# A change to a kernel

A Trainium2 kernel in Tile for eight cores. Each change is traced through the code before it is run; then its result is given, and at the end why.

## The inputs

From the reference program:

~~~python
D_MODEL = 1024
BATCH = 1
SEQ = 1024
DEPTH = 1
CTX_LEN = 256
GRID_W = 64
D_RNN = 1024
N_LRU_BLOCKS = 16
LRU_BLOCK = D_RNN // N_LRU_BLOCKS
CONV_W = 4
LRU_C = 8.0
N_HEADS = 16
HEAD_DIM = 64
D_NA = N_HEADS * HEAD_DIM
WIN_R = 8
WIN_C = 16
QBLK_C = 16
KBLK_C = 32
ROPE_BASE = 10000.0
N_EXPERTS = 16
D_EXPERT = 2048
EC_CAPACITY = 2
IN_SIZES = (D_RNN, D_RNN, D_NA, D_NA, D_NA, D_MODEL, D_MODEL)
N_IN = sum(IN_SIZES)
EPS = 1e-6
NEG_INF = -1e30
kernel_name = 'hybrid_rglru_natten_ecmoe_dit_layer'
_drawn_inputs = setup_float32
def setup_float32(seed: int = 0) -> dict:
    key = jax.random.key(0)
    ks = jax.random.split(key, 24)
    f32 = jnp.float32
    def nrm(k, shape, fan_in):
        return jax.random.normal(k, shape, f32) * (fan_in ** -0.5)
    def small(k, shape):
        return 0.02 * jax.random.normal(k, shape, f32)
    u = jax.random.uniform(ks[14], (DEPTH, 2, D_RNN), f32, minval=0.9, maxval=0.999)
    p = u ** (1.0 / LRU_C)
    lam = jnp.log(p) - jnp.log1p(-p)
    return {
        'x': jax.random.normal(ks[0], (BATCH, SEQ, D_MODEL), f32),
        'c': jax.random.normal(ks[1], (BATCH, D_MODEL), f32),
        'ctx': jax.random.normal(ks[2], (BATCH, CTX_LEN, D_MODEL), f32),
        'c_ctx': jax.random.normal(ks[3], (D_MODEL,), f32),
        'w_mod': nrm(ks[4], (DEPTH, D_MODEL, 6 * D_MODEL), D_MODEL),
        'b_mod': small(ks[5], (DEPTH, 6 * D_MODEL)),
        'w_in': nrm(ks[6], (DEPTH, D_MODEL, N_IN), D_MODEL),
        'b_in': small(ks[7], (DEPTH, N_IN)),
        'conv_w': nrm(ks[8], (DEPTH, CONV_W, D_RNN), CONV_W),
        'conv_b': small(ks[9], (DEPTH, D_RNN)),
        'lru_wa': nrm(ks[10], (DEPTH, 2, N_LRU_BLOCKS, LRU_BLOCK, LRU_BLOCK), LRU_BLOCK),
        'lru_ba': small(ks[11], (DEPTH, 2, D_RNN)),
        'lru_wi': nrm(ks[12], (DEPTH, 2, N_LRU_BLOCKS, LRU_BLOCK, LRU_BLOCK), LRU_BLOCK),
        'lru_bi': small(ks[13], (DEPTH, 2, D_RNN)),
        'lru_lambda': lam,
        'na_rpb': 0.1 * jax.random.normal(ks[15], (DEPTH, N_HEADS, 2 * WIN_R - 1, 2 * WIN_C - 1), f32),
        'w_proj_rnn': nrm(ks[16], (DEPTH, D_RNN, D_MODEL), D_RNN),
        'w_proj_na': nrm(ks[17], (DEPTH, D_NA, D_MODEL), D_NA),
        'w_out': nrm(ks[18], (DEPTH, D_MODEL, D_MODEL), D_MODEL),
        'w_router': nrm(ks[19], (DEPTH, D_MODEL, N_EXPERTS), D_MODEL),
        'w_exp_gate': nrm(ks[20], (DEPTH, N_EXPERTS, D_MODEL, D_EXPERT), D_MODEL),
        'w_exp_up': nrm(ks[21], (DEPTH, N_EXPERTS, D_MODEL, D_EXPERT), D_MODEL),
        'w_exp_down': nrm(ks[22], (DEPTH, N_EXPERTS, D_EXPERT, D_MODEL), D_EXPERT),
        'final_norm': 1.0 + small(ks[23], (D_MODEL,)),
    }
def setup_float32(seed=0):
    import zlib
    import numpy as np
    out = dict(_drawn_inputs(seed))
    spreads = {}
    factors = {'lru_ba': 22.211, 'lru_bi': 8.0, 'na_rpb': 23.407, 'final_norm': 8.725}
    for name, (base, spread) in spreads.items():
        noise = np.random.default_rng([zlib.crc32(name.encode()), seed]).standard_normal(out[name].shape)
        drawn = base * np.exp(spread * noise) if base else spread * noise
        out[name] = __import__('jax').numpy.asarray(drawn.astype(out[name].dtype))
    for name, factor in factors.items():
        out[name] = (out[name] * factor).astype(out[name].dtype)
    return out
def setup_inputs():
    return {k: jnp.asarray(v).astype(jnp.bfloat16) for k, v in setup_float32(0).items()}
~~~

## The kernel

This version passes the check below. Parts that the changes do not touch are left out, as marked.

~~~python
from contextlib import ExitStack
import ml_dtypes
import numpy as np
import concourse.bass as bass
from concourse import mybir
from concourse.kernels.custom_comms.mesh import (
    tile_mesh_allgather_device,
    tile_mesh_alltoall_device,
    tile_mesh_reducescatter_device,
)
F32 = mybir.dt.float32
BF16 = mybir.dt.bfloat16
AF = mybir.ActivationFunctionType
ALU = mybir.AluOpType
AX = mybir.AxisListType
GROUPS = [list(range(8))]
KS = (0, 8, 24, 32)
TY = (0, 1, 1, 2)
ALL3 = ("core_a", "core_b", "hbm")
def input_shard_spec():
    return {
        "conv_w": (None, None, ALL3),
        "conv_b": (None, ALL3),
        "lru_wa": (None, None, ALL3, None, None),
        "lru_ba": (None, None, ALL3),
        "lru_wi": (None, None, ALL3, None, None),
        "lru_bi": (None, None, ALL3),
        "lru_lambda": (None, None, ALL3),
        "na_rpb": (None, ALL3, None, None),
        "w_exp_gate": (None, ALL3, None, None),
        "w_exp_up": (None, ALL3, None, None),
        "w_exp_down": (None, ALL3, None, None),
    }
def _tables():
    bf = ml_dtypes.bfloat16
    ident = np.eye(128, dtype=np.float32)
    rot = np.zeros((128, 128), np.float32)
    for g in range(4):
        for i in range(16):
            rot[g * 32 + 16 + i, g * 32 + i] = -1.0
            rot[g * 32 + i, g * 32 + 16 + i] = 1.0
    tri = (np.arange(128)[:, None] < np.arange(128)[None, :]).astype(np.float32)
    cst = np.concatenate([ident, rot, tri], axis=1).astype(bf)
    t = np.arange(1024)
    inv = 10000.0 ** (-np.arange(16, dtype=np.float64) / 16)
    ang = np.zeros((64, 1024))
# ... lines 47 to 74 left out
def kernel(tc, ins, outs):
    nc = tc.nc
    V, S, G, T, SP = nc.vector, nc.scalar, nc.gpsimd, nc.tensor, nc.sync
# ... lines 78 to 84 left out
    rpb_d = nc.dram_tensor("rpb_pad", [1, 1088], BF16)
    tw_d = nc.dram_tensor("tw_scr", [16, 3 * 38 * 32], BF16)
    xg_d = nc.dram_tensor("xg_scr", [1024, 1024], BF16)
    def mms(out_ap, pairs):
        n = len(pairs)
        for i, (l, r) in enumerate(pairs):
            T.matmul(out_ap, lhsT=l, rhs=r, start=(i == 0), stop=(i == n - 1))
# ... lines 92 to 96 left out
    ):
        def psS(name="psS"):
            return PS.tile([128, 2, 512], F32, name=name, tag="S", bufs=2)
        def psM(shape, dt=F32, name="psM"):
            return PS.tile(shape, dt, name=name, tag="mm", bufs=3)
        def ps1(shape, dt=F32, name="ps1"):
            return PS.tile(shape, dt, name=name, tag="sm", bufs=1)
        def flat(ap):
            return ap.rearrange("p a b -> p (a b)")
        cnt = [0]
        def at(kb, shape, dt=BF16, name="t", bufs=None):
            cnt[0] += 1
            kw = {} if bufs is None else {"bufs": bufs, "tag": name}
            nm = f"{name}_{cnt[0]}" if bufs is None else name
            return M.tile(shape, dt, name=nm, offset=int(kb * 1024), **kw)
        SLOTS = [8 * i for i in range(8)] + [98 + 8 * i for i in range(5)] + [64 + 8 * i for i in range(4)]
        def warm(n):
            pw_ = ps1([128, 384], name="warm")
            for _ in range(n):
                T.matmul(pw_[:], lhsT=ident, rhs=cst[:], start=True, stop=True)
        def slot(i):
            return at(SLOTS[i], [128, 8, 512], name="w")
        cst = K.tile([128, 384], BF16, name="cst")
# ... lines 120 to 122 left out
        prm = K.tile([128, 24], F32, name="prm")
        prm2 = K.tile([128, 6], F32, name="prm2")
        mod1 = K.tile([128, 8, 4], F32, name="mod1")
        mod2 = K.tile([128, 8, 4], F32, name="mod2")
        yrT = K.tile([128, 8, 128], BF16, name="yrT")
        ynT = K.tile([128, 8, 128], BF16, name="ynT")
        sgT = K.tile([128, 8, 256], BF16, name="sgT")
        wrt = K.tile([128, 8, 16], BF16, name="wrt")
        ones = K.tile([128, 128], BF16, name="ones")
        V.memset(ones[:], 1.0)
        if True:
            prmb = K.tile([128, 24], BF16, name="prmb")
            prmm = K.tile([128, 6], BF16, name="prmm")
            ccb = K.tile([128, 8, 2], BF16, name="ccb")
# ... lines 137 to 159 left out
            epst = K.tile([128, 1], F32, name="epst")
            V.memset(epst[:], 1e-6)
            def xload(i):
                src = ins["x"][0, i * 128:(i + 1) * 128, :] if i < 8 else ins["ctx"][0, (i - 8) * 128:(i - 7) * 128, :]
                SP.dma_start(out=xraw[i][:], in_=src)
            for i in range(4):
# ... lines 166 to 184 left out
            def wload(s):
                SP.dma_start(out=win[:, :, s, :], in_=winv[:, :, s, bass.ds(pid * 128, 128)])
            wload(1)
            for g in range(2):
                ps_ = slice(64 * g, 64 * g + 64)
                SP.dma_start(out=lw[ps_, 0:2, 64 * g:64 * g + 64], in_=ins["lru_wa"][0, :, g].rearrange("d i j -> i d j"))
                SP.dma_start(out=lw[ps_, 2:4, 64 * g:64 * g + 64], in_=ins["lru_wi"][0, :, g].rearrange("d i j -> i d j"))
# ... lines 192 to 202 left out
            for half in range(2):
                for ty in range(3):
                    off = 1216 * ty + 32 * (4 if half == 0 else 0)
                    for h in range(2):
                        src = bass.AP(tw_d, off + 480 * h, [[32, 8], [3648, 16], [1, 384]])
# ... lines 208 to 219 left out
            def eload(key, t_):
                e, part, a, b = key
                if part == "d":
                    src = ins["w_exp_down"][0, e].rearrange("(k p) d -> p k d", p=128)[:, 8 * b:8 * b + 8, 512 * a:512 * a + 512]
                else:
                    nm = "w_exp_gate" if part == "g" else "w_exp_up"
                    src = ins[nm][0, e].rearrange("(j p) f -> p j f", p=128)[:, :, 512 * a:512 * a + 512]
                SP.dma_start(out=t_[:], in_=src)
                echunks[key] = t_
# ... lines 229 to 234 left out
            CSLOT = [6, 7] + list(range(8, 17)) + list(range(0, 6)) + [6, 7] + list(range(8, 13))
            def loadc(lo, hi, tok=None):
                for n in range(lo, hi):
                    t_ = slot(CSLOT[n])
                    if tok is not None:
                        G.tensor_copy(out=t_[0:1, 0, 0:1], in_=tok)
                    eload(order[n], t_)
            loadc(0, 2)
            ss = K.tile([128, 10], F32, name="ss")
            rs = K.tile([128, 10], F32, name="rs")
            sd = K.tile([128, 10], F32, name="sd")
            def stat(i):
                junk = at(118 + 2 * (i % 2), [128, 1024], name=f"junk{i % 2}", bufs=1)
                if i % 2 == 0 or i == 9:
                    S.activation(out=junk[:], in_=xraw[i][:], func=AF.Square, accum_out=ss[:, i:i + 1])
                else:
                    V.tensor_tensor_reduce(
                        out=junk[:], in0=xraw[i][:], in1=xraw[i][:], scale=1.0, scalar=0.0,
                        op0=ALU.mult, op1=ALU.add, accum_out=ss[:, i:i + 1],
                    )
            xhs = {}
            def scl(g):
                i = 2 * g
                S.activation(out=sd[:, i:i + 2], in_=ss[:, i:i + 2], func=AF.Sqrt, scale=1.0 / 1024, bias=epst[:])
                V.reciprocal(out=rs[:, i:i + 2], in_=sd[:, i:i + 2])
                for q_, eng in ((0, V), (1, V)):
                    xh = at(167, [128, 1024], name="xh", bufs=4)
                    eng.tensor_scalar(out=xh[:], in0=xraw[i + q_][:], scalar1=rs[:, i + q_:i + q_ + 1], scalar2=None, op0=ALU.mult)
                    xhs[i + q_] = xh
            def turn(g):
                for i in (2 * g, 2 * g + 1):
                    pt = psM([128, 8, 128], BF16, name="pt")
                    for j in range(8):
                        T.transpose(pt[:, j, :], xhs[i][:, j * 128:(j + 1) * 128], ident)
                    dst = xT[:, :, i * 128:(i + 1) * 128] if i < 8 else cT[:, :, (i - 8) * 128:(i - 7) * 128]
                    if i % 2 == 0:
                        V.tensor_copy(out=dst, in_=pt[:])
                    else:
                        S.copy(out=dst, in_=pt[:])
            cth = K.tile([128, 16], F32, name="cth")
            ccf = ccb[:].rearrange("p j v -> p (j v)")
            S.activation(out=cth[:], in_=ccf, func=AF.Tanh, scale=0.5)
            sqd = K.tile([128, 1], F32, name="sqd")
            S.activation(out=sqd[:], in_=epst[:], func=AF.Sqrt)
            V.scalar_tensor_tensor(out=cth[:], in0=cth[:], scalar=1.0, in1=ccf, op0=ALU.add, op1=ALU.mult)
            cs = K.tile([128, 8, 2], BF16, name="cs")
            V.tensor_scalar(out=cs[:].rearrange("p j v -> p (j v)"), in0=cth[:], scalar1=0.5, scalar2=None, op0=ALU.mult)
            V.tensor_copy(out=prm2[:], in_=prmm[:])
            for t in range(7):
# ... lines 284 to 290 left out
                if t == 4:
                    mine1 = K.tile([128, 4], F32, name="mine1")
                    pm = ps1([128, 4], name="pm")
                    for s in range(2):
                        mms(pm[:, 2 * s:2 * s + 2], [(wm[:, j, s, :], cs[:, j, :]) for j in range(8)])
                    for s in range(2):
                        S.activation(out=mine1[:, 2 * s:2 * s + 2], in_=pm[:, 2 * s:2 * s + 2], func=AF.Identity, bias=prm2[:, s:s + 1])
                    tile_mesh_allgather_device(tc, mod1[:], mine1[:], "R p f -> S p R f", replica_groups=GROUPS)
            V.tensor_scalar(out=mod1[:, :, 2:4], in0=mod1[:, :, 2:4], scalar1=1.0, scalar2=None, op0=ALU.add)
            for j in range(8):
                if j in (1, 5):
                    G.tensor_scalar(out=xT[:, j, :], in0=xT[:, j, :], scalar1=mod1[:, j, 2:3], scalar2=mod1[:, j, 0:1], op0=ALU.mult, op1=ALU.add)
                elif j == 3:
                    S.activation(out=xT[:, j, :], in_=xT[:, j, :], func=AF.Identity, scale=mod1[:, j, 2:3], bias=mod1[:, j, 0:1])
                else:
                    V.tensor_scalar(out=xT[:, j, :], in0=xT[:, j, :], scalar1=mod1[:, j, 2:3], scalar2=mod1[:, j, 0:1], op0=ALU.mult, op1=ALU.add)
            for j in range(8):
                if j % 2 == 0:
                    S.activation(out=cT[:, j, :], in_=cT[:, j, :], func=AF.Identity, scale=mod1[:, j, 3:4], bias=mod1[:, j, 1:2])
                else:
                    V.tensor_scalar(out=cT[:, j, :], in0=cT[:, j, :], scalar1=mod1[:, j, 3:4], scalar2=mod1[:, j, 1:2], op0=ALU.mult, op1=ALU.add)
            V.tensor_copy(out=prm[:, 0:18], in_=prmb[:, 0:18])
            def zmm(ps_ap, s, src, c0, n):
                mms(ps_ap, [(win[:, j, s, :], src[:, j, c0:c0 + n]) for j in range(8)])
            hb = K.tile([128, 4], F32, name="hb")
            sp4 = K.tile([128, 2], F32, name="sp4")
            nsp4 = K.tile([128, 2], F32, name="nsp4")
            bq = K.tile([128, 1], F32, name="bq")
# ... lines 319 to 336 left out
            kTr = kT[:].rearrange("p (r c) -> p r c", c=64)
            sg = at(187, [128, 8, 256], name="sg")
            hbg = K.tile([128, 2], F32, name="hbg")
            V.tensor_scalar(out=hbg[:], in0=prm[:, 5:7], scalar1=0.5, scalar2=None, op0=ALU.mult)
            yrnn = at(193, [128, 8, 128], name="yrnn")
            gts = {}
            def zev(s, src, c0, n, dst, scale=None, bias_=None, act=False):
                p = psM([128, n], name="pz")
                zmm(p[:], s, src, c0, n)
                if s == 1 or act:
                    kw = {} if scale is None else {"scale": scale}
                    S.activation(out=dst, in_=p[:], func=AF.Identity, bias=prm[:, s:s + 1] if bias_ is None else bias_, **kw)
                elif scale is None:
                    V.tensor_scalar(out=dst, in0=p[:], scalar1=prm[:, s:s + 1], scalar2=None, op0=ALU.add)
                else:
                    V.tensor_scalar(out=dst, in0=p[:], scalar1=prm[:, s:s + 1], scalar2=scale, op0=ALU.add, op1=ALU.mult)
            def qk_a(which, c):
                nat = at(167, [128, 512], name="nat", bufs=2)
                if which == 0:
                    zev(2, xT, 512 * c, 512, nat[:], 0.125, bq[:], act=True)
                else:
                    zev(3, xT, 512 * c, 512, nat[:])
                return nat
            def qk_b(which, c, nat):
                m1 = at(169, [128, 512], name="m1", bufs=2)
                m2 = at(171, [128, 512], name="m2", bufs=2)
                cs_ = slice(512 * c, 512 * c + 512)
                p2 = psM([128, 512], name="prot")
                T.matmul(p2[:], lhsT=rotm, rhs=nat[:], start=True, stop=True)
                V.tensor_tensor(out=m1[:], in0=nat[:], in1=trig[:, cs_], op=ALU.mult)
                V.tensor_tensor(out=m2[:], in0=p2[:], in1=trig[:, 1024 + 512 * c:1536 + 512 * c], op=ALU.mult)
                if which == 0:
                    for h in range(2):
                        hp = slice(64 * h, 64 * h + 64)
                        V.tensor_tensor(
                            out=qz[h][hp, c, :, ::-1, ::-1], in0=m1[hp].rearrange("p (r j c) -> p j r c", j=4, c=16),
                            in1=m2[hp].rearrange("p (r j c) -> p j r c", j=4, c=16), op=ALU.add,
                        )
                else:
                    V.tensor_tensor(out=kT[:, cs_], in0=m1[:], in1=m2[:], op=ALU.add)
            def conv(src, s0, d0, n):
                p = psM([128, n], name="pconv")
                mms(p[:], [(dg[:, k, :], src[:, s0 + k:s0 + k + n]) for k in range(4)])
                V.tensor_scalar(out=xc[:, d0:d0 + n], in0=p[:], scalar1=prm[:, 11:12], scalar2=None, op0=ALU.add)
            def lgate(gi, d):
                g_ = at((110, 105)[gi], [128, 1280], F32 if gi == 0 else BF16, name=f"gt{gi}", bufs=2)
                p = psS("pgate")
                p2 = psM([128, 256], name="pgate2")
                for c in range(2):
                    T.matmul(p[:, c, :], lhsT=lw[:, gi * 2 + d, :], rhs=xc[:, 256 * d + 512 * c:256 * d + 512 * c + 512], start=True, stop=True)
                T.matmul(p2[:], lhsT=lw[:, gi * 2 + d, :], rhs=xc[:, 256 * d + 1024:256 * d + 1280], start=True, stop=True)
                S.activation(out=g_[:, 0:1024], in_=flat(p[:]), func=AF.Tanh, scale=0.5, bias=hb[:, gi * 2 + d:gi * 2 + d + 1])
                S.activation(out=g_[:, 1024:1280], in_=p2[:], func=AF.Tanh, scale=0.5, bias=hb[:, gi * 2 + d:gi * 2 + d + 1])
                gts[d, gi] = g_
            def coef(d):
                a_ = at(120, [128, 1280], F32, name="a_", bufs=2)
                th = at(130, [128, 1280], name="th", bufs=2)
                S.activation(out=a_[:], in_=gts[d, 0][:], func=AF.Exp, scale=nsp4[:, d:d + 1], bias=nsp4[:, d:d + 1])
                S.activation(out=th[:], in_=gts[d, 0][:], func=AF.Tanh, scale=sp4[:, d:d + 1], bias=sp4[:, d:d + 1])
                G.tensor_tensor(out=gts[d, 0][:], in0=a_[:], in1=a_[:], op=ALU.mult)
                gts[d, 2], gts[d, 3] = a_, th
            def igate(d):
                V.scalar_tensor_tensor(out=gts[d, 1][:], in0=gts[d, 1][:], scalar=1.0, in1=xc[:, 256 * d:256 * d + 1280], op0=ALU.add, op1=ALU.mult)
# ... lines 400 to 402 left out
            mine2 = K.tile([128, 4], F32, name="mine2")
            pm2 = ps1([128, 4], name="pm2")
            for q_, s in enumerate((2, 3, 4, 5)):
                mms(pm2[:, q_:q_ + 1], [(wm[:, j, s, :], cs[:, j, 0:1]) for j in range(8)])
            V.tensor_tensor(out=mine2[:], in0=pm2[:], in1=prm2[:, 2:6], op=ALU.add)
            V.tensor_scalar(out=mine2[:, 2:3], in0=mine2[:, 2:3], scalar1=1.0, scalar2=None, op0=ALU.add)
            tile_mesh_allgather_device(tc, mod2[:], mine2[:], "R p f -> S p R f", replica_groups=GROUPS)
            V.tensor_scalar(out=nsp4[:], in0=sp4[:], scalar1=-4.0, scalar2=None, op0=ALU.mult)
            V.tensor_scalar(out=sp4[:], in0=sp4[:], scalar1=4.0, scalar2=None, op0=ALU.mult)
# ... lines 412 to 416 left out
            def maskadd(half):
                for ty in range(3):
                    (G if half == 0 else V).tensor_tensor(
                        out=bias[:, half, ty * 2:ty * 2 + 2, :], in0=bias[:, half, ty * 2:ty * 2 + 2, :],
                        in1=maskt[:, half, ty:ty + 1, :].broadcast_to([128, 2, 384]), op=ALU.add,
                    )
# ... lines 423 to 434 left out
            coef(1)
            V.scalar_tensor_tensor(out=gts[0, 3][:], in0=gts[0, 0][:], scalar=1.0, in1=gts[0, 3][:], op0=ALU.add, op1=ALU.mult)
            natq0 = qk_a(0, 0)
            igate(1)
            natq1 = qk_a(0, 1)
            qk_b(0, 0, natq0)
            V.scalar_tensor_tensor(out=gts[1, 3][:], in0=gts[1, 0][:], scalar=1.0, in1=gts[1, 3][:], op0=ALU.add, op1=ALU.mult)
            S.activation(out=gts[0, 3][:], in_=gts[0, 3][:], func=AF.Sqrt, scale=0.25, bias=0.0)
            zev(4, xT, 0, 512, vT[:, 0:512], act=True)
            zev(4, xT, 512, 512, vT[:, 512:1024], act=True)
            qk_b(0, 1, natq1)
            S.activation(out=gts[1, 3][:], in_=gts[1, 3][:], func=AF.Sqrt, scale=0.25, bias=0.0)
            zev(4, cT, 0, 256, vcT[:])
            V.tensor_tensor(out=gts[0, 3][:], in0=gts[0, 3][:], in1=gts[0, 1][:], op=ALU.mult)
            vTr = vT[:].rearrange("p (r c) -> p r c", c=64)
            vw = at(176, [128, 4, 512], name="vw")
            for rh in range(2):
                for j in range(4):
                    G.tensor_copy(
                        out=vw[:, j, 256 * rh:256 * rh + 256].rearrange("p (r c) -> p r c", c=32),
                        in_=vTr[:, 8 * rh:8 * rh + 8, KS[j]:KS[j] + 32],
                    )
            ygl = at(136, [128, 1024], name="ygl")
            p = psS("pyg")
            for c in range(2):
                zmm(p[:, c, :], 0, xT, 512 * c, 512)
            S.activation(out=ygl[:], in_=flat(p[:]), func=AF.Gelu_apprx_tanh, bias=prm[:, 0:1])
            def scan(d):
                a_, th, o = gts[d, 2], gts[d, 3], gts[d, 0]
                if d == 0:
                    V.tensor_tensor_scan(out=o[:], data0=a_[:], data1=th[:], initial=0.0, op0=ALU.mult, op1=ALU.add)
                else:
                    V.tensor_tensor_scan(out=o[:, ::-1], data0=a_[:, ::-1], data1=th[:, ::-1], initial=0.0, op0=ALU.mult, op1=ALU.add)
            scan(0)
            V.tensor_tensor(out=gts[1, 3][:], in0=gts[1, 3][:], in1=gts[1, 1][:], op=ALU.mult)
            vb = at(153, [128, 4, 4, 128], name="vb")
            vcb = at(157, [128, 2, 128], name="vcb")
            pt = psM([128, 2, 128], BF16, name="ptc")
            for b in range(2):
                T.transpose(pt[:, b, :], vcT[:, 128 * b:128 * b + 128], ident)
            S.copy(out=vcb[:], in_=pt[:])
            for rb in range(4):
                pt = psM([128, 4, 128], BF16, name="ptv")
                for j in range(4):
                    T.transpose(pt[:, j, :], vw[:, j, 128 * rb:128 * rb + 128], ident)
                if rb % 2 == 0:
                    S.copy(out=vb[:, rb], in_=pt[:])
                else:
                    V.tensor_copy(out=vb[:, rb], in_=pt[:])
            gq = []
            for gi in range(2):
                for c in range(2):
                    gq += [(gi, c, j) for j in range(8)]
            gst = {}
            def gate_step(n):
                for _ in range(n):
                    if not gq:
                        return
                    gi, c, j = gq.pop(0)
                    if j == 0:
                        gst["p"] = psM([128, 512], name="pgz")
                    p = gst["p"]
                    T.matmul(p[:], lhsT=win[:, j, 5 + gi, :], rhs=xT[:, j, 512 * c:512 * c + 512], start=(j == 0), stop=(j == 7))
                    if j == 7:
                        tg = at(166, [128, 512], name="tg", bufs=1)
                        S.activation(out=tg[:], in_=p[:], func=AF.Tanh, scale=0.5, bias=hbg[:, gi:gi + 1])
                        G.tensor_scalar(
                            out=sg[:, 4 * c:4 * c + 4, 128 * gi:128 * gi + 128], in0=tg[:].rearrange("p (a b) -> p a b", b=128),
                            scalar1=0.5, scalar2=0.5, op0=ALU.mult, op1=ALU.add,
                        )
            def yrnn_out():
                hs = gts[0, 2]
                G.tensor_tensor(out=hs[:, 0:1024], in0=gts[0, 0][:, 256:1280], in1=gts[1, 0][:, 0:1024], op=ALU.add)
                G.tensor_tensor(out=flat(yrnn[:]), in0=hs[:, 0:1024], in1=ygl[:], op=ALU.mult)
                tile_mesh_alltoall_device(tc, yrT[:], yrnn[:], replica_groups=GROUPS)
            st = {}
            def stA(it):
                half, j, h = it // 8, (it // 2) % 4, it % 2
                qv = qz[h][:, half, j].rearrange("p r c -> p (r c)")
                kv = kTr[:, 4 * half:4 * half + 12, KS[j]:KS[j] + 32]
                bt = bias[:, half, TY[j] * 2 + h, :]
                sc = psS("sc")
                T.matmul(sc[:, 0, 0:320], lhsT=qv, rhs=kv[:, 0:10, :], start=True, stop=False)
                T.matmul(sc[:, 1, 64:320], lhsT=qv, rhs=kcT[:], start=True, stop=True)
                T.matmul(sc[:, 1, 0:64], lhsT=qv, rhs=kv[:, 10:12, :], start=True, stop=False)
                T.matmul(sc[:, 0, 0:320], lhsT=ident, rhs=bt[:, 0:320], start=False, stop=True)
                T.matmul(sc[:, 1, 0:64], lhsT=ident, rhs=bt[:, 320:384], start=False, stop=True)
                nm = K.tile([128, 1], F32, name="nm", tag="nm", bufs=4)
                V.tensor_reduce(out=nm[:], in_=sc[:, :, 0:320], axis=AX.XY, op=ALU.max, negate=True)
                st[it] = [sc, nm, None]
            def stE(it):
                sc, nm, _ = st[it]
                P = at(158, [128, 640], name="P", bufs=3)
                sm = K.tile([128, 1], F32, name="sm", tag="sm", bufs=4)
                S.activation(out=P[:].rearrange("p (a b) -> p a b", a=2), in_=sc[:, :, 0:320], func=AF.Exp, bias=nm[:], accum_out=sm[:])
                st[it] = [P, sm, None]
            def stB(it):
                P, sm, _ = st[it]
                pt = psM([128, 640], BF16, name="ptp")
                for b in range(5):
                    T.transpose(pt[:, 128 * b:128 * b + 128], P[:, 128 * b:128 * b + 128], ident)
                PT = at(161.75, [128, 640], name="PT", bufs=3)
                if it % 4 == 0 or (it >= 9 and it % 2 == 0):
                    V.tensor_copy(out=PT[:], in_=pt[:])
                else:
                    S.copy(out=PT[:], in_=pt[:])
                st[it][2] = PT
            def stC(it):
                half, j, h = it // 8, (it // 2) % 4, it % 2
                _, sm, PT = st[it]
                ri = K.tile([128, 1], F32, name="ri", tag="ri", bufs=4)
                V.reciprocal(out=ri[:], in_=sm[:])
                if h == 0:
                    st["osb", it // 2] = at((157.5, 176)[it // 2 % 2], [128, 128], name=f"osb{it // 2 % 2}", bufs=2)
                    st["po"] = ps1([128, 2, 64], name="po")
                osb, po = st["osb", it // 2], st["po"]
                pr = []
                for b in range(5):
                    vv = vb[:, half + b, j, 64 * h:64 * h + 64] if b < 3 else vcb[:, b - 3, 64 * h:64 * h + 64]
                    pr.append((PT[:, 128 * b:128 * b + 128], vv))
                mms(po[:, h], pr)
                V.tensor_scalar(out=osb[:, 64 * h:64 * h + 64], in0=po[:, h], scalar1=ri[:], scalar2=None, op0=ALU.mult)
            def stD(it):
                half, j = it // 8, (it // 2) % 4
                if True:
                    pt = psM([128, 128], BF16, name="pto")
                    T.transpose(pt[:], st["osb", it // 2][:], ident)
                    V.tensor_copy(out=ynr[:, 8 * half:8 * half + 8, 16 * j:16 * j + 16], in_=pt[:].rearrange("p (r c) -> p r c", c=16)[:, ::-1, ::-1])
            g1b = at(167, [128, 1024], name="g1b")
            g2b = at(169, [128, 1024], name="g2b")
            mod2b = K.tile([128, 8, 4], BF16, name="mod2b")
            wrs = K.tile([128, 8, 16], BF16, name="wrs")
            brt = K.tile([128, 16], F32, name="brt")
            def gbc(dst, s, hh):
                if s == 0 and hh == 0:
                    V.tensor_copy(out=mod2b[:], in_=mod2[:])
                pb = psM([128, 512], name="pb")
                for r in range(4):
                    T.matmul(pb[:, 128 * r:128 * r + 128], lhsT=mod2b[:, 4 * hh + r, s:s + 1].broadcast_to([128, 128]), rhs=ident, start=True, stop=True)
                S.copy(out=dst[:, 512 * hh:512 * hh + 512], in_=pb[:])
            def router_prep():
                for j in range(8):
                    V.tensor_scalar(out=wrs[:, j, :], in0=wrt[:, j, :], scalar1=mod2[:, j, 2:3], scalar2=None, op0=ALU.mult)
                pbr = psM([128, 16], name="pbr")
                mms(pbr[:], [(mod2b[:, j, 1:2].broadcast_to([128, 128]), wrt[:, j, :]) for j in range(8)])
                V.tensor_copy(out=brt[:], in_=pbr[:])
            pas = []
            def proj_rnn(mh):
                pa = psM([128, 512], name="pa")
                for m in range(4):
                    mms(pa[:, 128 * m:128 * m + 128], [(wt["w_proj_rnn", mh][:, k, 128 * m:128 * m + 128], yrT[:, k, :]) for k in range(8)])
                pas.append(pa)
            def proj_rnn_out(mh):
                ta = at(171 + 2 * mh, [128, 512], F32, name="ta")
                V.tensor_tensor(out=ta[:].rearrange("p (a b) -> p a b", b=128), in0=pas[mh][:].rearrange("p (a b) -> p a b", b=128), in1=sgT[:, 4 * mh:4 * mh + 4, 0:128], op=ALU.mult)
                pas[mh] = ta
            extra = {
                3: lambda: scan(1),
                6: lambda: (yrnn_out(), gbc(g1b, 0, 0)), 7: lambda: (loadc(2, 7), gbc(g1b, 0, 1)),
                8: lambda: gbc(g2b, 3, 0), 9: lambda: gbc(g2b, 3, 1), 10: router_prep,
                11: lambda: tile_mesh_alltoall_device(tc, sgT[:], sg[:], replica_groups=GROUPS),
                15: lambda: proj_rnn(0),
                19: lambda: proj_rnn_out(0),
            }
            gsteps = [2, 2, 8, 2, 2, 8, 2, 3, 3]
            for it in range(24):
                if 4 <= it <= 19:
                    stC(it - 4)
                if 1 <= it <= 16:
                    stE(it - 1)
                if 2 <= it <= 17:
                    stB(it - 2)
                if it < 16:
                    stA(it)
                if it < len(gsteps):
                    gate_step(gsteps[it])
                if it >= 7 and it % 2 == 1 and it - 7 < 16:
                    stD(it - 7)
                if it in extra:
                    extra[it]()
            proj_rnn(1)
            proj_rnn_out(1)
            tile_mesh_alltoall_device(tc, ynT[:], yna[:], replica_groups=GROUPS)
        if True:
            xown = at(138, [128, 1024], BF16, name="xown")
            fnb = at(140, [128, 1024], BF16, name="fnb")
            identf = at(142, [128, 1153], F32, name="identf")
            iota_t = identf[:, 128:1152]
            iota_p = identf[:, 1152:1153]
            SP.dma_start(out=xown[:], in_=ins["x"][0, bass.ds(pid * 128, 128), :])
            SP.dma_start(out=identf[:], in_=identf_d[:])
            loadc(7, 11, ynT[0:1, 0, 0:1])
            mixT = at(147, [128, 8, 128], name="mixT")
            for mh in range(2):
                pn = psM([128, 512], name="pn")
                for m in range(4):
                    mms(pn[:, 128 * m:128 * m + 128], [(wt["w_proj_na", mh][:, k, 128 * m:128 * m + 128], ynT[:, k, :]) for k in range(8)])
                tn = at(175, [128, 512], F32, name="f5", bufs=2)
                V.tensor_tensor(out=tn[:].rearrange("p (a b) -> p a b", b=128), in0=pn[:].rearrange("p (a b) -> p a b", b=128), in1=sgT[:, 4 * mh:4 * mh + 4, 128:256], op=ALU.mult)
                V.tensor_tensor(out=flat(mixT[:, 4 * mh:4 * mh + 4, :]), in0=pas[mh][:], in1=tn[:], op=ALU.add)
            x1 = at(155, [128, 1024], F32, name="x1")
            sq = K.tile([128, 4], F32, name="sq")
            pw = K.tile([128, 1], F32, name="pw")
            V.memset(pw[:], -0.5)
            def half_sq(src, hh, col):
                junk = at(195, [128, 512], name="junk2")
                S.activation(out=junk[:], in_=src[:, 512 * hh:512 * hh + 512], func=AF.Square, accum_out=sq[:, col + hh:col + hh + 1])
            def rms_scale(col, nm):
                V.tensor_tensor(out=sq[:, col:col + 1], in0=sq[:, col:col + 1], in1=sq[:, col + 1:col + 2], op=ALU.add)
                V.tensor_scalar(out=sq[:, col:col + 1], in0=sq[:, col:col + 1], scalar1=1.0 / 1024, scalar2=1e-6, op0=ALU.mult, op1=ALU.add)
                r_ = K.tile([128, 1], F32, name=nm + "rs")
                G.tensor_tensor(out=r_[:], in0=sq[:, col:col + 1], in1=pw[:], op=ALU.pow)
                return r_
# ... lines 648 to 650 left out
            for hh in range(2):
                hs_ = slice(512 * hh, 512 * hh + 512)
                po = psM([128, 512], name="pout")
                mms(po[:], [(mixT[:, k, :], wt["w_out", hh][:, k, :]) for k in range(8)])
                V.tensor_tensor(out=x1[:, hs_], in0=po[:], in1=g1b[:, hs_], op=ALU.mult)
                V.tensor_tensor(out=xb[:, hs_], in0=x1[:, hs_], in1=xown[:, hs_], op=ALU.add)
                half_sq(xb, hh, 0)
            for hh in range(2):
                pt = psM([128, 4, 128], BF16, name="ptx")
                for j in range(4):
                    T.transpose(pt[:, j, :], xb[:, 512 * hh + 128 * j:512 * hh + 128 * j + 128], ident)
                S.copy(out=xhT[:, 4 * hh:4 * hh + 4, :], in_=pt[:])
            r2 = rms_scale(0, "n2")
            pl = ps1([128, 16], name="pl")
            mms(pl[:], [(xhT[:, j, :], wrs[:, j, :]) for j in range(8)])
            warm(20)
            lg = K.tile([128, 16], F32, name="lg")
            V.scalar_tensor_tensor(out=lg[:], in0=pl[:], scalar=r2[:], in1=brt[:], op0=ALU.mult, op1=ALU.add)
            lm = K.tile([128, 1], F32, name="lm")
            V.tensor_reduce(out=lm[:], in_=lg[:], axis=AX.X, op=ALU.max, negate=True)
            ex = K.tile([128, 16], F32, name="ex")
            es = K.tile([128, 1], F32, name="es")
            S.activation(out=ex[:], in_=lg[:], func=AF.Exp, bias=lm[:], accum_out=es[:])
            er = K.tile([128, 1], F32, name="er")
            V.reciprocal(out=er[:], in_=es[:])
            aff = K.tile([128, 8, 2], F32, name="aff")
            V.tensor_scalar(out=flat(aff[:]), in0=ex[:], scalar1=er[:], scalar2=None, op0=ALU.mult)
            af = K.tile([128, 8, 2], F32, name="af")
            V.tensor_scalar(out=xh[:], in0=xb[:], scalar1=r2[:], scalar2=None, op0=ALU.mult)
            tile_mesh_alltoall_device(tc, af[:], aff[:], replica_groups=GROUPS)
            tile_mesh_allgather_device(tc, xg_d[:].rearrange("(r p) f -> r p f", p=128), xh[:], "R p f -> S R p f", replica_groups=GROUPS)
            V.tensor_tensor(out=x1[:], in0=x1[:], in1=xown[:], op=ALU.add)
            loadc(11, 13, af[0:1, 0, 0:1])
            SP.dma_start(out=fnb[:], in_=ins["final_norm"][:].partition_broadcast(128))
            xeT = [[at(159 + 2 * e + hf, [128, 4, 128], name=f"xeT{e}{hf}") for hf in range(2)] for e in range(2)]
            GT = at(163, [128, 2, 1024], name="GT")
            idxf = K.tile([128, 2], F32, name="idxf")
            idxu = [K.tile([128, 1], mybir.dt.uint32, name=f"idxu{e}") for e in range(2)]
# ... lines 689 to 693 left out
            def bcast(e):
                ab = at((181, 151)[e], [128, 1024], F32, name="abc")
                for hh in range(2):
                    pb = psM([128, 512], name="pabc")
                    for r in range(4):
                        T.matmul(pb[:, 128 * r:128 * r + 128], lhsT=af[:, 4 * hh + r, e:e + 1].broadcast_to([128, 128]), rhs=identf[:, 0:128], start=True, stop=True)
                    S.copy(out=ab[:, 512 * hh:512 * hh + 512], in_=pb[:])
                abt[e] = ab
            def diag_eq(e, Qa):
                for i in range(8):
                    G.tensor_scalar(out=Qa[:, i, :], in0=abt[e][:, 128 * i:128 * i + 128], scalar1=af[:, i, e:e + 1], scalar2=None, op0=ALU.is_equal)
                G.tensor_tensor(out=Qa[:], in0=Qa[:], in1=tri3.broadcast_to([128, 8, 128]), op=ALU.mult)
            tri3 = cst[:, 256:384].rearrange("p (o c) -> p o c", o=1)
            def rank_first():
                ab = abt[0]
                C = {}
                for i in (7, 6):
                    C[i] = at((189, 191)[i - 6], [128, 1024], name=f"C{i}")
                    s_ = slice(0, 128 * (i + 1))
                    S.activation(out=C[i][:, s_], in_=ab[:, s_], func=AF.Sign, scale=-1.0, bias=af[:, i, 0:1])
                    S.activation(out=C[i][:, s_], in_=C[i][:, s_], func=AF.Relu)
                Qa = at(193, [128, 8, 128], name="Qa0")
                diag_eq(0, Qa)
                def cv(i):
                    if i == 6:
                        V.tensor_scalar(out=C[i][:, 896:], in0=ab[:, 896:], scalar1=af[:, i, 0:1], scalar2=None, op0=ALU.is_le)
                        return
                    C[i] = at(185, [128, 1024], name="C", bufs=2)
                    V.tensor_scalar(out=C[i][:, 128 * (i + 1):], in0=ab[:, 128 * (i + 1):], scalar1=af[:, i, 0:1], scalar2=None, op0=ALU.is_le)
                    V.tensor_scalar(out=C[i][:, 0:128 * (i + 1)], in0=ab[:, 0:128 * (i + 1)], scalar1=af[:, i, 0:1], scalar2=None, op0=ALU.is_lt)
                rk = psS("rank")
                rkt[0] = rk
                def cm(i):
                    for hh in range(2):
                        T.matmul(rk[:, hh, :], lhsT=ones[:], rhs=C[i][:, 512 * hh:512 * hh + 512], start=(i == 0), stop=(i == 5))
                def qm(i):
                    T.matmul(flat(rk[:])[:, 128 * i:128 * i + 128], lhsT=ones[:], rhs=Qa[:, i, :], start=False, stop=False)
# ... lines 731 to 742 left out
            def rank_second_v(i):
# ... lines 744 to 750 left out
                if i == 0:
                    V.tensor_scalar(out=acc[:, 128:], in0=ab[:, 128:], scalar1=a_i, scalar2=None, op0=ALU.is_le)
                    V.tensor_scalar(out=acc[:, 0:128], in0=ab[:, 0:128], scalar1=a_i, scalar2=None, op0=ALU.is_lt)
                else:
                    if i < 7:
                        s_ = slice(128 * (i + 1), 1024)
                        V.scalar_tensor_tensor(out=acc[:, s_], in0=ab[:, s_], scalar=a_i, in1=acc[:, s_], op0=ALU.is_le, op1=ALU.add)
                    s_ = slice(0, 128 * (i + 1))
                    V.scalar_tensor_tensor(out=acc[:, s_], in0=ab[:, s_], scalar=a_i, in1=acc[:, s_], op0=ALU.is_lt, op1=ALU.add)
            def rank_second_mm():
                rk = psS("rank")
                rkt[1] = rk
                for hh in range(2):
                    s_ = slice(512 * hh, 512 * hh + 512)
                    T.matmul(rk[:, hh, :], lhsT=ones[:], rhs=cq["a"][:, s_], start=True, stop=False)
                    T.matmul(rk[:, hh, :], lhsT=ones[:], rhs=flat(cq["q"][:])[:, s_], start=False, stop=True)
            def pick(e):
                ab, rk = abt[e], rkt[e]
                dum = at(189, [128, 1024], name="dum")
                V.scalar_tensor_tensor(out=dum[:], in0=flat(rk[:]), scalar=iota_p, in1=iota_t, op0=ALU.is_equal, op1=ALU.mult, accum_out=idxf[:, e:e + 1])
                V.tensor_copy(out=idxu[e][:], in_=idxf[:, e:e + 1])
                xe = at(192, [128, 1024], name="xe")
                G.indirect_dma_start(xe[:], None, xg_d[:], bass.IndirectOffsetOnAxis(ap=idxu[e][:], axis=0))
                return xe
            def gates_of(e):
                V.scalar_tensor_tensor(out=GT[:, e], in0=flat(rkt[e][:]), scalar=iota_p, in1=abt[e][:], op0=ALU.is_equal, op1=ALU.mult)
            def dispatch(e, xe):
                for hf in range(2):
                    pt = psM([128, 4, 128], BF16, name="ptxe")
                    for j in range(4):
                        T.transpose(pt[:, j, :], xe[:, 512 * hf + 128 * j:512 * hf + 128 * j + 128], ident)
                    for j in range(4):
                        jj = 4 * hf + j
                        if hf == 0:
                            V.tensor_scalar(out=xeT[e][hf][:, j, :], in0=pt[:, j, :], scalar1=mod2[:, jj, 2:3], scalar2=mod2[:, jj, 1:2], op0=ALU.mult, op1=ALU.add)
                        else:
                            S.activation(out=xeT[e][hf][:, j, :], in_=pt[:, j, :], func=AF.Identity, scale=mod2[:, jj, 2:3], bias=mod2[:, jj, 1:2])
            def ffn(e, q_, hid, mid=None):
                pg = psM([128, 512], name="pg")
                pu = psM([128, 512], name="pu")
                for (pp, w) in ((pg, echunks[e, "g", q_, 0]), (pu, echunks[e, "u", q_, 0])):
                    for f in range(4):
                        mms(pp[:, 128 * f:128 * f + 128], [(w[:, j, 128 * f:128 * f + 128], xeT[e][j // 4][:, j % 4, :]) for j in range(8)])
                if mid is not None:
                    mid()
                sl = at(175, [128, 512], F32, name="f5", bufs=2)
                S.activation(out=sl[:], in_=pg[:], func=AF.Silu)
                V.tensor_tensor(out=flat(hid[:, 4 * q_:4 * q_ + 4, :]), in0=pu[:], in1=sl[:], op=ALU.mult)
            def down(e, c0, n, hid):
                pd = psM([128, n], name="pd")
                hh, o = c0 // 512, c0 % 512
                mms(pd[:], [(hid[:, k, :], echunks[e, "d", hh, k // 8][:, k % 8, o:o + n]) for k in range(16)])
                V.tensor_tensor(out=ye[:, e, c0:c0 + n], in0=pd[:], in1=g2b[:, c0:c0 + n], op=ALU.mult)
            def combine(dq):
                for i in range(8):
                    pc = psM([128, 256], name="pc")
                    mms(pc[:], [(GT[:, e, 128 * i:128 * i + 128], ye[:, e, 256 * dq:256 * dq + 256]) for e in range(2)])
                    if i % 2 == 0:
                        S.copy(out=mo[dq][:, i, :], in_=pc[:])
                    else:
                        V.tensor_copy(out=mo[dq][:, i, :], in_=pc[:])
                tile_mesh_reducescatter_device(tc, mred[dq][:], mo[dq][:], "R p S n -> S p n", replica_groups=GROUPS)
# ... lines 813 to 842 left out
            sq3 = K.tile([128, 4], F32, name="sq3")
# ... lines 844 to 850 left out
            r3 = K.tile([128, 1], F32, name="r3")
# ... lines 852 to 858 left out
~~~

## The check

Each version is built for the chip and then run in the instruction-level simulator with its race detector on. The run must end, and the outputs must be finite and agree with the reference within bounds. A version can fail by a data race, a semaphore race, a deadlock, NaN or inf, wrong values, a read of memory that it has not written, or a refusal by the build. The simulator fills memory that was never written with NaN and refuses most reads of bytes that still belong to an earlier tile. Tile gives a tile its slot at its first write; tiles of one tag take their slots in the order in which the code first writes them, while other ready work may be reordered; a deadlock over slots is found when the kernel is built.

## Change 1, to the kernel above

~~~diff
--- before.py
+++ after.py
@@ -16,6 +16,7 @@
 GROUPS = [list(range(8))]
 KS = (0, 8, 24, 32)
 TY = (0, 1, 1, 2)
+SCANP = True
 ALL3 = ("core_a", "core_b", "hbm")
 def input_shard_spec():
     return {
@@ -461,7 +462,9 @@
             S.activation(out=ygl[:], in_=flat(p[:]), func=AF.Gelu_apprx_tanh, bias=prm[:, 0:1])
             def scan(d):
                 a_, th, o = gts[d, 2], gts[d, 3], gts[d, 0]
-                if d == 0:
+                if d == 1 and SCANP:
+                    G.tensor_tensor_scan(out=o[:, ::-1], data0=a_[:, ::-1], data1=th[:, ::-1], initial=0.0, op0=ALU.mult, op1=ALU.add)
+                elif d == 0:
                     V.tensor_tensor_scan(out=o[:], data0=a_[:], data1=th[:], initial=0.0, op0=ALU.mult, op1=ALU.add)
                 else:
                     V.tensor_tensor_scan(out=o[:, ::-1], data0=a_[:, ::-1], data1=th[:, ::-1], initial=0.0, op0=ALU.mult, op1=ALU.add)
@@ -492,7 +495,7 @@
                         return
                     gi, c, j = gq.pop(0)
                     if j == 0:
-                        gst["p"] = psM([128, 512], name="pgz")
+                        gst["p"] = ps1([128, 512], name="pgz")
                     p = gst["p"]
                     T.matmul(p[:], lhsT=win[:, j, 5 + gi, :], rhs=xT[:, j, 512 * c:512 * c + 512], start=(j == 0), stop=(j == 7))
                     if j == 7:
@@ -534,7 +537,7 @@
                 for b in range(5):
                     T.transpose(pt[:, 128 * b:128 * b + 128], P[:, 128 * b:128 * b + 128], ident)
                 PT = at(161.75, [128, 640], name="PT", bufs=3)
-                if it % 4 == 0 or (it >= 9 and it % 2 == 0):
+                if it % 4 == 0 or (it >= 7 and it % 2 == 0):
                     V.tensor_copy(out=PT[:], in_=pt[:])
                 else:
                     S.copy(out=PT[:], in_=pt[:])
@@ -546,14 +549,14 @@
                 V.reciprocal(out=ri[:], in_=sm[:])
                 if h == 0:
                     st["osb", it // 2] = at((157.5, 176)[it // 2 % 2], [128, 128], name=f"osb{it // 2 % 2}", bufs=2)
-                    st["po"] = ps1([128, 2, 64], name="po")
-                osb, po = st["osb", it // 2], st["po"]
+                osb = st["osb", it // 2]
+                po = psM([128, 64], name="po")
                 pr = []
                 for b in range(5):
                     vv = vb[:, half + b, j, 64 * h:64 * h + 64] if b < 3 else vcb[:, b - 3, 64 * h:64 * h + 64]
                     pr.append((PT[:, 128 * b:128 * b + 128], vv))
-                mms(po[:, h], pr)
-                V.tensor_scalar(out=osb[:, 64 * h:64 * h + 64], in0=po[:, h], scalar1=ri[:], scalar2=None, op0=ALU.mult)
+                mms(po[:], pr)
+                V.tensor_scalar(out=osb[:, 64 * h:64 * h + 64], in0=po[:], scalar1=ri[:], scalar2=None, op0=ALU.mult)
             def stD(it):
                 half, j = it // 8, (it // 2) % 4
                 if True:
@@ -568,7 +571,7 @@
             def gbc(dst, s, hh):
                 if s == 0 and hh == 0:
                     V.tensor_copy(out=mod2b[:], in_=mod2[:])
-                pb = psM([128, 512], name="pb")
+                pb = ps1([128, 512], name="pb")
                 for r in range(4):
                     T.matmul(pb[:, 128 * r:128 * r + 128], lhsT=mod2b[:, 4 * hh + r, s:s + 1].broadcast_to([128, 128]), rhs=ident, start=True, stop=True)
                 S.copy(out=dst[:, 512 * hh:512 * hh + 512], in_=pb[:])
@@ -580,23 +583,26 @@
                 V.tensor_copy(out=brt[:], in_=pbr[:])
             pas = []
             def proj_rnn(mh):
-                pa = psM([128, 512], name="pa")
+                if mh == 0:
+                    pas.append(psS("pa"))
                 for m in range(4):
-                    mms(pa[:, 128 * m:128 * m + 128], [(wt["w_proj_rnn", mh][:, k, 128 * m:128 * m + 128], yrT[:, k, :]) for k in range(8)])
-                pas.append(pa)
-            def proj_rnn_out(mh):
-                ta = at(171 + 2 * mh, [128, 512], F32, name="ta")
-                V.tensor_tensor(out=ta[:].rearrange("p (a b) -> p a b", b=128), in0=pas[mh][:].rearrange("p (a b) -> p a b", b=128), in1=sgT[:, 4 * mh:4 * mh + 4, 0:128], op=ALU.mult)
-                pas[mh] = ta
+                    mms(pas[0][:, mh, 128 * m:128 * m + 128], [(wt["w_proj_rnn", mh][:, k, 128 * m:128 * m + 128], yrT[:, k, :]) for k in range(8)])
+            def proj_rnn_out():
+                pa = pas.pop()
+                for mh in range(2):
+                    ta = at(171 + 2 * mh, [128, 512], F32, name="ta")
+                    V.tensor_tensor(out=ta[:].rearrange("p (a b) -> p a b", b=128), in0=pa[:, mh].rearrange("p (a b) -> p a b", b=128), in1=sgT[:, 4 * mh:4 * mh + 4, 0:128], op=ALU.mult)
+                    pas.append(ta)
             extra = {
-                3: lambda: scan(1),
-                6: lambda: (yrnn_out(), gbc(g1b, 0, 0)), 7: lambda: (loadc(2, 7), gbc(g1b, 0, 1)),
-                8: lambda: gbc(g2b, 3, 0), 9: lambda: gbc(g2b, 3, 1), 10: router_prep,
-                11: lambda: tile_mesh_alltoall_device(tc, sgT[:], sg[:], replica_groups=GROUPS),
-                15: lambda: proj_rnn(0),
-                19: lambda: proj_rnn_out(0),
+                0: lambda: scan(1),
+                6: yrnn_out, 7: lambda: loadc(2, 7),
+                16: lambda: tile_mesh_alltoall_device(tc, sgT[:], sg[:], replica_groups=GROUPS),
             }
-            gsteps = [2, 2, 8, 2, 2, 8, 2, 3, 3]
+            late = {
+                16: lambda: gbc(g1b, 0, 0), 17: lambda: (gbc(g1b, 0, 1), router_prep()), 18: lambda: proj_rnn(0),
+                19: lambda: gbc(g2b, 3, 0), 20: lambda: (gbc(g2b, 3, 1), proj_rnn(1)),
+            }
+            gsteps = [2] * 16
             for it in range(24):
                 if 4 <= it <= 19:
                     stC(it - 4)
@@ -612,8 +618,9 @@
                     stD(it - 7)
                 if it in extra:
                     extra[it]()
-            proj_rnn(1)
-            proj_rnn_out(1)
+                if it in late:
+                    late[it]()
+            proj_rnn_out()
             tile_mesh_alltoall_device(tc, ynT[:], yna[:], replica_groups=GROUPS)
         if True:
             xown = at(138, [128, 1024], BF16, name="xown")
~~~

### Trace

1. The diff, hunk by hunk.
 - `SCANP = True`: a module constant.
 - `scan`: for `d == 1` the reversed scan moves from V to G. It touches `gts[1,0]` (out), `gts[1,2]` and `gts[1,3]`.
 - `gate_step`: `pgz` moves from PSUM tag "mm" (3 banks) to "sm" (1 bank).
 - `stB`: the threshold in the PT copy's engine choice goes from 9 to 7.
 - `stC`: `po` goes from one "sm" tile `[128,2,64]` per head pair to one "mm" tile `[128,64]` per call.
 - `gbc`: `pb` goes from "mm" to "sm".
 - `proj_rnn`/`proj_rnn_out`: one "S" tile (2 banks) replaces two "mm" tiles; `pas` changes its contents.
 - `extra`/`late`/`gsteps`: scan(1) goes to trip 0, the `sgT` exchange to 16, `gbc`, `router_prep` and `proj_rnn` to 16–20, and the gate steps become 2 per trip.
 - The calls after the loop: one `proj_rnn_out()`.

2. The scan's operands. `a_` is F32 `[128,1280]` at 120 KiB, `th` is BF16 at 130, and `o` is F32 at 110. All are SBUF, so the rule that GpSimd cannot touch PSUM is kept. The dtypes, shapes and reversed views are those that V took. The open question is whether GpSimd has this scan at all. The Trainium skill's GPSIMD page describes software kernels on the Q7 cores and lists common operations; it neither lists nor excludes a tensor-tensor scan, so the Trainium skill does not say. The recurrence runs along the free axis, so each core can keep to its own 16 partitions. This stays a build risk, with no printed line against it.

3. The scan's data. Does it read finished inputs at trip 0? `gts[1,3]` is last written by `V.tensor_tensor(out=gts[1,3][:], ... in1=gts[1,1][:], op=ALU.mult)` right after `scan(0)`, before the loop. `a_` is written by `S.activation` in `coef(1)`. The output `gts[1,0]` held the squared coefficient, last read by `V.scalar_tensor_tensor(out=gts[1,3][:], in0=gts[1,0][:], ...)`, also before the loop. Tile tracks these accesses across engines and adds the waits. The consumer is `yrnn_out` at trip 6, `in1=gts[1,0][:, 0:1024]`, now on the same engine. Does the missing barrier between Q7 cores matter? An elementwise add reads, on each core, the partitions that core wrote. The skill's stale-read hazard needs a different core's partitions, so it does not arise here.

4. The gate queue. `gq` holds 2·2·8 = 32 entries, and `[2]*16` also pops 32.
 - Trip 0 pops j=0,1 and makes a `pgz`; trip 3 pops j=6,7 and evacuates by `tg`.
 - Trip 7 ends the second group and trip 11 the third.
 - Trip 15 pops j=6,7 of gi=1, c=1, the last.
 Each `pgz` lives four trips in the single "sm" bank. Could another "sm" tile be wanted meanwhile and close a cycle? `po` has left that tag; `pb` starts at trip 16; `pm2` was read before the loop. The next `pgz` starts after the previous one's Tanh. No second "sm" tile is interleaved.

5. Accumulation in that bank. `pgz` starts with j=0 and accumulates over four trips with other TensorE work between. A start elsewhere clears has_written bits only in its own bank, and no other tile shares the "sm" bank while `pgz` lives. `[128,512]` F32 is 2048 bytes, exactly one bank.

6. The PT copy condition. For it = 7 nothing changes, being odd; it = 8 already satisfied `it % 4 == 0`. From 10 up both forms agree. The hunk alters no instruction.

7. `stC`. On trip 4 it makes `po` for it 0: five matmuls, start on b=0, stop on b=4, then V reads `po[:]` into columns 0:64 of `osb`; trip 5 fills 64:128. `st["po"]` has no remaining reader. The tag "mm" now serves `po`, `ptp` and `pto`, each evacuated by an instruction in the same call, so three slots rotate without one being held across trips. The PSUM total is 4 + 3 + 1 = 8 banks, unchanged.

8. Order inside a trip. `stC(it-4)` reads the PT written by `stB` two trips earlier; three PT buffers cover it-4, it-3 and it-2. At trip 19 `stC(15)` runs and `stD(12)` follows; at trip 22 no `stD` runs, and trip 21 takes `stD(14)`. Pair 7's halves were both written by trip 19, so `osb` is complete.

9. `late`. `mod2b` is written by `gbc(g1b, 0, 0)` at trip 16; its readers `gbc(g1b,0,1)` and `router_prep` come at 17 and `gbc(g2b,...)` at 19 and 20. Definition precedes use. `g1b` (167–169 KiB) and `g2b` (169–171) overlie `nat` and `m1`, read before the loop. Each `pb` fills one bank with four complete groups and is copied out, and the "sm" bank is free because gate work ended on trip 15.

10. `proj_rnn`. At trip 18 `psS("pa")` takes an "S" pair. The last `sc` was written on trip 15 and read by `stE(15)` on trip 16, so a slot can be released. mh=0 writes bank 0 and mh=1 bank 1 at trip 20. Groups within a bank use disjoint columns and finish one before the next starts, so cleared bits harm no open sum. `proj_rnn_out` pops `pa`, then appends the two `ta`. Later `pas[mh][:]` reads `[128,512]` tiles, as before. The following "S" tile is `rank`, well after V has read `pa`.

11. The exchanges. `sg` gets its last G write from trip 15's gate step; the `sgT` exchange comes at 16, after that trip's stages, so all of `sg` is written. Its readers, `proj_rnn_out` and the `tn` multiply, follow the loop. The collective order stays yrnn, sg, yna. Do loads overwrite gate inputs still in use until trip 15? `loadc(2, 7)` takes slots 8–12, 98–138 KiB, and waits for the scan tiles that `yrnn_out` reads. `loadc(7, 11, ...)` takes 64–96 KiB, after the loop. The addresses of `win`, `xT` and the `wt` loads are in left-out lines; Tile orders an overlapping tile's first write after the earlier readers.

12. `tg` at 166 KiB with one buffer is 1 KiB, ending at 167 where `g1b` begins; PT's three buffers end at 165.5. G may be held by the long scan before its first `tg` read at trip 3, but the scan needs nothing from the gate, so this is delay without a cycle.

13. Weighing. The regrouped PSUM tags, the step count and the moved reads all close. The riskiest new access is the scan on G, whose data is closed by the V multiply into `gts[1,3]` before the loop and by the read in `yrnn_out`. A refusal of that instruction on GpSimd is the remaining way to fail. The forecast is that the version will probably pass.

Verdict before the run: it passes the check (chance of passing: 73 in 100).

### Result

The version was refused by the build.

~~~text
ValueError: I-802: Engine Pool is invalid for TensorScalarPtr instruction. Must be DVE. A tensor_tensor_scan runs only on the Vector engine (DVE), and the compiler refuses the program. Use nc.vector.tensor_tensor_scan
~~~

## Trying a fix

Step 2 left open whether GpSimd has this scan; the build's I-802 answers: Engine Pool is invalid, DVE is required. The only `G.tensor_tensor_scan` is the `SCANP` branch for `d == 1`. It must run on V; the move to trip 0 and the regroupings stay, untouched by the refusal.

~~~diff
--- before.py
+++ after.py
@@ -464,5 +464,5 @@
                 a_, th, o = gts[d, 2], gts[d, 3], gts[d, 0]
                 if d == 1 and SCANP:
-                    G.tensor_tensor_scan(out=o[:, ::-1], data0=a_[:, ::-1], data1=th[:, ::-1], initial=0.0, op0=ALU.mult, op1=ALU.add)
+                    V.tensor_tensor_scan(out=o[:, ::-1], data0=a_[:, ::-1], data1=th[:, ::-1], initial=0.0, op0=ALU.mult, op1=ALU.add)
                 elif d == 0:
                     V.tensor_tensor_scan(out=o[:], data0=a_[:], data1=th[:], initial=0.0, op0=ALU.mult, op1=ALU.add)
~~~

No scan is left on Pool, and V already took these exact views and dtypes before the change. The inputs are complete before trip 0, and `yrnn_out` at trip 6 now waits across engines, as it did before. PSUM stays at 4 + 3 + 1 = 8 banks. The refusal may have hidden a slot deadlock or a race around the moved exchange and loads, since some lines are left out, but the printed lifetimes close, so a pass is likely. Chance of passing: 85 in 100.

The patched version passed the check.

The run confirms that the engine of this one scan was what the build refused, and that no second fault was hidden behind it for the check; it was not run on a chip. The patch cures the fault and adds no extra order. It gives up the move of `scan(1)` off V, so the `SCANP` branch now does the same as the `else` branch. The printed lines show no other place to mend.

## Why change 1 failed

The rule comes from the build: a `tensor_tensor_scan` is accepted on the Vector engine alone. The entry `0: lambda: scan(1)` in `extra` reaches the new branch, while `scan(0)` still goes to V. Before the change the reversed scan had the same views, dtypes and initial value, so only its engine protected it.

On a chip. The build refuses this version, so no program exists and nothing reaches a chip.

The trace in hindsight. The forecast went wrong on the point that step 2 left open. Step 2 called it "a build risk, with no printed line against it", and step 13 called a refusal "the remaining way to fail" and still forecast a pass. The assumption was that Pool would probably accept the operation.

The code gave a hint rather than a proof: both scans stood on V, while in the printed lines G was given only elementwise work, copies and the indirect DMA. The Trainium skill's VectorE page names `tensor_tensor_scan` among the instructions whose operands the compiler back end compares. That too is a hint; the build's own rule decides the case.

The pass of the patched version agrees with steps 4 to 12, which found no second fault, though no run tested their points one by one. Step 3's argument for the scan on G was never run. Step 7's list of the tiles that the tag "mm" now serves is incomplete: `router_prep` also takes `pbr` from it at trip 17, but `pbr` is evacuated in the same call too, so the conclusion stands.

To carry over. When a change moves an instruction to another engine, check first whether that engine accepts it. The build allows a `tensor_tensor_scan` only on the Vector engine, whatever its operands' memory and ordering.
